# A change to a kernel

A Trainium2 kernel in Tile for eight cores. Each change is traced through the code before it is run; then its result is given, and at the end why.

## The inputs

From the reference program:

~~~python
D_MODEL = 1024
BATCH = 1
SEQ = 128
DEPTH = 4
DEC_BATCH = 1
DEC_SEQ = 512
PAST_LEN = 128
GRID_W = 64
N_MIXERS = 3
N_HEADS = 16
N_KV_HEADS = 4
HEAD_DIM = D_MODEL // N_HEADS
Q_PER_KV = N_HEADS // N_KV_HEADS
QKV_DIM = (N_HEADS + 2 * N_KV_HEADS) * HEAD_DIM
WINDOW = 128
BLOCK = 128
ROPE_THETA = 10000.0
POOL_WINDOWS = (2, 4, 8, 16)
N_POOL_GROUPS = 4
POOL_GROUP_DIM = D_MODEL // N_POOL_GROUPS
N_FFT_GROUPS = 4
FFT_GROUP_DIM = D_MODEL // N_FFT_GROUPS
D_FF = ((8 * D_MODEL // 3 + 127) // 128) * 128
CONV_W = 3
EPS = 1e-6
NEG_INF = -1e30
N_ATTN_LAYERS = (DEPTH + 2) // 3
N_POOL_LAYERS = (DEPTH + 1) // 3
N_FFT_LAYERS = DEPTH // 3
kernel_name = 'hybrid_diffusion_prefix_trunk_step'
_drawn_inputs = setup_float32
def setup_float32(seed: int = 0) -> dict:
    key = jax.random.key(0)
    ks = jax.random.split(key, 24)
    def nrm(k, shape, scale=1.0):
        return jax.random.normal(k, shape, jnp.float32) * scale
    cache_shape = (DEC_BATCH, N_ATTN_LAYERS, PAST_LEN, N_KV_HEADS, HEAD_DIM)
    return {
        'x_prompt': nrm(ks[0], (BATCH, SEQ, D_MODEL)),
        'x_sample': nrm(ks[1], (DEC_BATCH, DEC_SEQ, D_MODEL)),
        'cache_k': nrm(ks[2], cache_shape),
        'cache_v': nrm(ks[3], cache_shape),
        'c': nrm(ks[4], (DEC_BATCH, D_MODEL)),
        'c_ctx': nrm(ks[5], (D_MODEL,)),
        'norm_mix': 1.0 + nrm(ks[6], (DEPTH, D_MODEL), 0.1),
        'norm_ffn': 1.0 + nrm(ks[7], (DEPTH, D_MODEL), 0.1),
        'ada_w': nrm(ks[8], (DEPTH, D_MODEL, 6 * D_MODEL), 0.5 * D_MODEL ** -0.5),
        'ada_b': nrm(ks[9], (DEPTH, 6 * D_MODEL), 0.02),
        'attn_w_qkv': nrm(ks[10], (N_ATTN_LAYERS, D_MODEL, QKV_DIM), D_MODEL ** -0.5),
        'attn_q_norm': 1.0 + nrm(ks[11], (N_ATTN_LAYERS, HEAD_DIM), 0.1),
        'attn_k_norm': 1.0 + nrm(ks[12], (N_ATTN_LAYERS, HEAD_DIM), 0.1),
        'attn_sink': nrm(ks[13], (N_ATTN_LAYERS, N_HEADS)),
        'attn_w_o': nrm(ks[14], (N_ATTN_LAYERS, N_HEADS * HEAD_DIM, D_MODEL), (N_HEADS * HEAD_DIM) ** -0.5),
        'pool_w': nrm(ks[15], (N_POOL_LAYERS, N_POOL_GROUPS, POOL_GROUP_DIM, POOL_GROUP_DIM), POOL_GROUP_DIM ** -0.5),
        'pool_scale': 1.0 + nrm(ks[16], (N_POOL_LAYERS, D_MODEL), 0.1),
        'fnet_w': nrm(ks[17], (N_FFT_LAYERS, D_MODEL, D_MODEL), D_MODEL ** -0.5),
        'ffn_w_in': nrm(ks[18], (DEPTH, D_MODEL, 2 * D_FF), D_MODEL ** -0.5),
        'ffn_conv_w': nrm(ks[19], (DEPTH, CONV_W, 2 * D_FF), CONV_W ** -0.5),
        'ffn_conv_b': nrm(ks[20], (DEPTH, 2 * D_FF), 0.02),
        'ffn_w_out': nrm(ks[21], (DEPTH, D_FF, D_MODEL), D_FF ** -0.5),
    }
def setup_float32(seed=0):
    import zlib
    import numpy as np
    out = dict(_drawn_inputs(seed))
    spreads = {}
    factors = {'cache_k': 3.174, 'attn_q_norm': 8.0, 'attn_sink': 8.0, 'ffn_conv_b': 5.079}
    for name, (base, spread) in spreads.items():
        noise = np.random.default_rng([zlib.crc32(name.encode()), seed]).standard_normal(out[name].shape)
        drawn = base * np.exp(spread * noise) if base else spread * noise
        out[name] = __import__('jax').numpy.asarray(drawn.astype(out[name].dtype))
    for name, factor in factors.items():
        out[name] = (out[name] * factor).astype(out[name].dtype)
    return out
def setup_inputs():
    return {k: jnp.asarray(v).astype(jnp.bfloat16) for k, v in setup_float32(0).items()}
~~~

## The kernel

This version passes the check below. Parts that the changes do not touch are left out, as marked.

~~~python
import math
import numpy as np
import ml_dtypes
from concourse import mybir, bass
M8 = ("core_a", "core_b", "hbm")
ALU = mybir.AluOpType
ACT = mybir.ActivationFunctionType
AX = mybir.AxisListType
BF = mybir.dt.bfloat16
F32 = mybir.dt.float32
I32 = mybir.dt.int32
EPS = 1e-6
P = 128
CH = [(256, 0), (256, 0), (128, 1)]
# ... lines 15 to 80 left out
def kernel(tc, ins, outs):
    nc = tc.nc
    V, S, G, T, SP = nc.vector, nc.scalar, nc.gpsimd, nc.tensor, nc.sync
# ... lines 84 to 89 left out
    with st:
# ... lines 91 to 93 left out
        kp = st.enter_context(tc.sbuf_pool(name="work", bufs=2))
        sp = st.enter_context(tc.sbuf_pool(name="small", bufs=2))
# ... lines 96 to 103 left out
        ident = cp.tile([P, P], BF, name="ident")
        rows = cp.tile([64, P], BF, name="rows")
        scr = cp.tile([P, 8], F32, name="scr")
        V.memset(scr[:, bass.ds(pidv, 1)], 0.0)
        S.dma_start(out=rows[0:8, :], in_=ins["c"].rearrange("b (k p) -> (b k) p", p=P))
        S.dma_start(out=rows[8:16, :], in_=ins["c_ctx"].rearrange("(k p) -> k p", p=P))
        S.dma_start(out=ident[:], in_=tabs["ident"][:, :])
        S.dma_start(out=rows[16:40, :], in_=ins["ada_b"].rearrange("l (t p) -> (l t) p", p=P))
        S.dma_start(out=rows[40:44, :], in_=ins["norm_mix"][:, :])
        S.dma_start(out=rows[44:48, :], in_=ins["norm_ffn"][:, :])
        G.dma_start(out=rows[48:49, :], in_=ins["pool_scale"][:, :])
        adaw = {}
        def load_ada(l, mark=None):
            t = wp.tile([P, 8, 768], BF, name="adaw", tag="adaw", bufs=1)
            src = ins["ada_w"][l].rearrange("(k p) c -> p k c", p=P)
            w = 4 if l else 2
            for h in range(0, 8, w):
                load(t[:, h:h + w], src[:, h:h + w], mark)
            adaw[l] = t
        load_ada(0)
        xin = cp.tile([P, 5, P], BF, name="xin")
        G.dma_start(out=xin[:, 0:4, :], in_=ins["x_sample"][0].rearrange("(t p) c -> p t c", p=P))
        G.dma_start(out=xin[:, 4, :], in_=ins["x_prompt"][0])
# ... lines 127 to 202 left out
        NT = [n // P for n, _ in CH]
# ... lines 204 to 219 left out
        pt = ps([P, 64], BF, "tp", 1)
# ... lines 221 to 224 left out
        S.activation(out=csil[:].rearrange("p k c -> p c k"), in_=cols[:, 0:16].rearrange("p (c k) -> p c k", c=2), func=ACT.Silu)
# ... lines 226 to 228 left out
        def ada(l):
            ms = sp.tile([P, 6, 2], F32, name="ms", tag="ms")
            for h in range(2):
                pa = ps([P, 6, 2], F32, "mm", 3)
                for t in range(6):
                    for k in range(4):
                        T.matmul(pa[:, t, :], lhsT=adaw[l][:, 4 * h + k, t * P:(t + 1) * P], rhs=csil[:, 4 * h + k, :], start=(k == 0), stop=(k == 3))
                trig["ms", l] = V.tensor_tensor(out=ms[:], in0=pa[:], in1=(ms[:] if h else adab[:, l, :].unsqueeze(2).broadcast_to([P, 6, 2])), op=ALU.add)
            trig[l] = bcast(Mb[:, l], ms[:].rearrange("p t c -> p (t c)"), repeat="R p f -> S p R f")
            yield
        def ada_own(l):
            mv = Mb[:, l].rearrange("p r (t c) -> p (r t) c", c=2).rearrange("p (m j) c -> p m j c", m=6)
            o = cp.tile([P, 6, 2], F32, name=f"own{l}")
            V.tensor_copy(o[:].unsqueeze(2), mv[:, :, bass.ds(pidv, 1), :])
            gs = cp.tile([P, 2, 2], F32, name=f"gs{l}")
            for w in range(2):
                V.scalar_tensor_tensor(out=gs[:, w, :], in0=o[:, 3 * w + 1, :], scalar=1.0, in1=cols[:, 40 + 4 * w + l:41 + 4 * w + l].broadcast_to([P, 2]), op0=ALU.add, op1=ALU.mult)
            sh = cp.tile([P, 2, 8, 2], BF, name=f"sh{l}")
            own[l] = (o, gs, sh)
        def ada_shift(l):
            mv = Mb[:, l].rearrange("p r (t c) -> p (r t) c", c=2).rearrange("p (m j) c -> p m j c", m=6)
            V.tensor_copy(own[l][2][:], mv[:, 0::3, :, :])
        for _ in ada(0):
            pass
        xc = [cp.tile([P, n], F32, name=f"x{c}") for c, (n, _) in enumerate(CH)]
        load_rope(trig["ms", 0])
        sq0 = []
        pq0 = ps([P, 8], F32, "sc", 4)
        for c in range(3):
            for i in range(NT[c]):
                t = 2 * c + i
                pt = ps([P, P], BF, "mm", 3)
                T.transpose(pt[:], xin[:, t, :], ident[:])
                (V.tensor_copy if i == 0 else S.copy)(xc[c][:, i * P:(i + 1) * P], pt[:])
            sq = kp.tile([P, CH[c][0]], BF, name=f"sq{c}", tag=f"sq{c}")
            S.activation(out=sq[:], in_=xc[c][:], func=ACT.Square)
            sq0.append(sq)
        for c in range(3):
            for i in range(NT[c]):
# ... lines 268 to 271 left out
        def prep_rope(j):
            g3 = gq8[:, j, :].rearrange("p (h d) -> p h d", h=3)
            V.tensor_copy(g3[:, 0:2, :], gqk[:, j, 0, :].unsqueeze(1).broadcast_to([P, 2, 64]))
            V.tensor_scalar(out=g3[:, 2, :], in0=gqk[:, j, 1, :], scalar1=8.0, scalar2=None, op0=ALU.mult)
            g4 = gq8[:, j, :].rearrange("p (g s e) -> p g s e", s=2, e=16)
            gw = sp.tile([P, 192], BF, name="gw", tag="gw")
            w4 = gw[:].rearrange("p (g s e) -> p g s e", s=2, e=16)
            for s_ in range(2):
                V.tensor_copy(w4[:, :, s_, :], g4[:, :, 1 - s_, :])
            V.tensor_tensor(out=cg[:, j], in0=rope[:, 0].rearrange("p (t f) -> p t f", t=4), in1=gq8[:, j, :].unsqueeze(1).broadcast_to([P, 4, 192]), op=ALU.mult)
            V.tensor_tensor(out=sg_[:, j], in0=rope[:, 1].rearrange("p (t f) -> p t f", t=4), in1=gw[:].unsqueeze(1).broadcast_to([P, 4, 192]), op=ALU.mult)
# ... lines 283 to 285 left out
        def prep_attn():
            V.tensor_copy(sinks[:].unsqueeze(2), sink[:].rearrange("p j (k t) -> p j k t", t=2)[:, :, bass.ds(pidv, 1), :])
            V.tensor_scalar(out=nsink[:], in0=sinks[:], scalar1=-1.0, scalar2=None, op0=ALU.mult)
            for j in range(2):
                G.tensor_copy(ckin[:, j, 1, :], ckin[:, j, 0, :])
                pt = ps([P, P], BF, "tp", 1)
                T.transpose(pt[:], ckin[:, j].rearrange("p a d -> p (a d)"), ident[:])
# ... lines 293 to 295 left out
        def prep_conv():
            pt = ps([P, 3, 32], BF, "tp", 1)
            for t in range(3):
                T.transpose(pt[:, t, :], cw[:, t * P:(t + 1) * P], ident[0:32, 0:32])
# ... lines 300 to 302 left out
        def prep_ffn(l):
            sh = own[l][2]
            pw_ = ps([P, 6, 2], F32, "tp", 1)
            for mt in range(3):
                for h in range(2):
                    for k in range(8):
                        T.matmul(pw_[:, 2 * mt + h, :], lhsT=win[l][:, k, h, mt * P:(mt + 1) * P], rhs=sh[:, 1, k, :], start=(k == 0), stop=(k == 7))
            pad = kp.tile([P, 6, 2], BF, name="pad", tag="pad")
            V.tensor_scalar(out=pad[:], in0=pw_[:], scalar1=-1.0, scalar2=None, op0=ALU.mult)
            cb = kp.tile([P, 6, 2], F32, name="cb", tag="cb")
            cvv = convs[:].rearrange("p t (h l) -> p t h l", h=2)[:, :, :, l].unsqueeze(3).broadcast_to([P, 3, 2, 2])
            cbb = convc[:, :, 24:32].rearrange("p t (h l) -> p t h l", h=2)[:, :, :, l].unsqueeze(3).broadcast_to([P, 3, 2, 2])
            c4 = cb[:].rearrange("p (t h) c -> p t h c", h=2)
            V.tensor_tensor(out=c4, in0=pw_[:].rearrange("p (t h) c -> p t h c", h=2), in1=cvv, op=ALU.mult)
            V.tensor_tensor(out=c4, in0=c4, in1=cbb, op=ALU.add)
            ffc[l] = (pad, cb)
# ... lines 319 to 325 stand in the diff
                    V.tensor_scalar(out=dgs[l][:, 2 * mt + h, i, :], in0=ident[:], scalar1=convc[:, mt, q:q + 1], scalar2=None, op0=ALU.mult)
        bias = {}
        def prep_bias(l, j, conds=(0, 1)):
            sh = own[l][2]
            for cd in conds:
                pb = ps([P, 256], F32, "sc", 4)
                for k in range(8):
                    T.matmul(pb[:], lhsT=sh[:, 0, k, cd:cd + 1].broadcast_to([P, P]), rhs=wqkv[j][:, k, :], start=(k == 0), stop=(k == 7))
                b = kp.tile([P, 256], F32, name="qb", tag=f"rb{cd}", bufs=1)
                V.tensor_copy(b[:], pb[:])
                bias[j, cd] = b
                yield
        Wcs = cp.tile([P, 8, 256], BF, name="Wcs")
        def prep_fft():
            fv = fw[:].rearrange("p (g j) c -> p g j c", j=2)
            wv = Wcs[:].rearrange("p (g t) c -> p g t c", t=2)
            for ct in range(2):
                for s_ in range(2):
                    pf = ps([P, 4, P], F32, "sc", 4)
                    for jt in range(2):
                        T.matmul(pf[:], lhsT=dftD[:, jt, s_, ct * P:(ct + 1) * P], rhs=fv[:, :, jt, :], start=(jt == 0), stop=(jt == 1))
                    V.tensor_copy(wv[:, :, ct, s_ * P:(s_ + 1) * P], pf[:])
                    yield
        fsv = cp.tile([P, 2], F32, name="fsv")
        def prep_fsv(l):
# ... lines 351 to 359 stand in the diff
                try:
                    next(bg[0])
                    n -= 1
                except StopIteration:
                    bg.pop(0)
        def drain():
            while bg:
                fill(1)
        mhalf = cp.tile([P, 8], F32, name="mhalf")
        V.memset(mhalf[:], -0.5)
        def rsqrt(out, v, w):
            G.tensor_tensor(out=out, in0=v, in1=mhalf[:, 0:w], op=ALU.pow)
# ... lines 372 to 374 left out
        def send_a(l, w, c):
            n, cd = CH[c]
            hf = kp.tile([P, WID[c] // 2], F32, name=f"hs{c}", tag=f"hs{c}")
            sq = kp.tile([P, n], BF, name=f"sq{c}", tag=f"sq{c}")
            S.activation(out=sq[:], in_=xc[c][:], func=ACT.Square)
            V.tensor_scalar(out=hf[:].bitcast(BF)[:, 0:n], in0=xc[c][:], scalar1=own[l][1][:, w, cd:cd + 1], scalar2=None, op0=ALU.mult)
            pend[c] = (hf, sq)
        def send_b(c):
            n, cd = CH[c]
            hf, sq = pend[c]
            g = gen[c]
            gen[c] ^= 1
            pq = ps([P, 2], F32, "tp", 1)
            for i in range(NT[c]):
                T.matmul(pq[:, i:i + 1], lhsT=sq[:, i * P:(i + 1) * P], rhs=ones[:], start=True, stop=True)
            V.tensor_scalar(out=hf[:, n // 2:], in0=pq[:, 0:NT[c]], scalar1=EPS / 8, scalar2=None, op0=ALU.add)
            cur[c] = Hb[g][c]
            return bcast(Hb[g][c][:], hf[:], repeat="R p f -> S p R f")
        def recv(c):
            n = CH[c][0]
            Hf = cur[c]
            v = sp.tile([P, NT[c]], F32, name="ssv", tag=f"ssv{c}")
            V.tensor_reduce(out=v[:], in_=Hf[:, :, n // 2:].rearrange("p r t -> p t r"), axis=AX.X, op=ALU.add)
            r = sp.tile([P, NT[c]], F32, name="rr", tag=f"rr{c}")
            rsqrt(r[:], v[:], NT[c])
            return Hf[:].bitcast(BF), r
        def add_x(c, psum, gain):
            V.scalar_tensor_tensor(out=xc[c][:], in0=psum, scalar=gain, in1=xc[c][:], op0=ALU.mult, op1=ALU.add)
        qkT, vt, ys = {}, {}, {}
        def qkv_mm(j, c, H):
            pq = ps([P, NT[c], 256], F32, "mm", 3)
            for i in range(NT[c]):
                for k in range(8):
                    T.matmul(pq[:, i, :], lhsT=H[:, k, i * P:(i + 1) * P], rhs=wqkv[j][:, k, :], start=(k == 0), stop=(k == 7))
            return pq
        class Post:
            def __init__(self, j, c, pqs, r):
                self.j, self.c, self.pqs, self.r = j, c, pqs, r
                self.nt = NT[c]
            def rotate(self):
                j, c, nt = self.j, self.c, self.nt
                cd = CH[c][1]
                self.qf = qf = kp.tile([P, nt, 256], BF, name="qf", tag=f"qf{nt}", bufs=2)
                for i in range(nt):
                    V.scalar_tensor_tensor(out=qf[:, i, :], in0=self.pqs[:, i, :], scalar=self.r[:, i:i + 1], in1=bias[j, cd][:], op0=ALU.mult, op1=ALU.add)
                self.sq = kp.tile([P, nt, 192], F32, name="qsq", tag=("zs0" if c == 0 else "zs1" if c == 1 else "zs2"), bufs=1)
                S.activation(out=self.sq[:], in_=qf[:, :, 0:192], func=ACT.Square)
                self.t1 = t1 = kp.tile([P, nt, 192], BF, name="rt1", tag="rt1", bufs=2)
                if cd == 1:
                    V.tensor_tensor(out=t1[:, 0, :], in0=qf[:, 0, 0:192], in1=gq8[:, j, :], op=ALU.mult)
                else:
                    t2 = kp.tile([P, nt, 192], BF, name="rt2", tag="rt2", bufs=2)
                    V.tensor_tensor(out=t1[:], in0=qf[:, :, 0:192], in1=cg[:, j, 2 * c:2 * c + nt, :], op=ALU.mult)
                    for i in range(nt):
                        for s_ in range(2):
                            q4 = qf[:, i, 0:192].rearrange("p (g s e) -> p g s e", s=2, e=16)
                            o4 = t2[:, i].rearrange("p (g s e) -> p g s e", s=2, e=16)
                            sn = sg_[:, j, 2 * c + i, :].rearrange("p (g s e) -> p g s e", s=2, e=16)
                            V.tensor_tensor(out=o4[:, :, s_, :], in0=q4[:, :, 1 - s_, :], in1=sn[:, :, s_, :], op=ALU.mult)
                    V.tensor_tensor(out=t1[:], in0=t1[:], in1=t2[:], op=ALU.add)
            def norms(self):
                nt = self.nt
                v = sp.tile([P, nt * 3], F32, name="qv", tag=f"qv{nt}")
# ... lines 438 to 452 stand in the diff
                    G.tensor_copy(self.kvs[:, 64:128], qf[:, 0, 192:256])
# ... lines 454 to 459 stand in the diff
                T.transpose(pt[:, 0:128], qk[:, i, 0:128], ident[:])
                T.transpose(pt[:, 128:256], qk[:, i, 128:256], ident[:])
                t = kp.tile([P, 256], BF, name="qkT", tag=f"qkT{2 * c + i}", bufs=1)
                (V.tensor_copy if i == 0 else S.copy)(t[:], pt[:])
                qkT[2 * c + i] = t
        def at_keys(j, t):
# ... lines 466 to 474 left out
        os_t = {}
        def at_mm(j, t):
# ... lines 477 to 479 left out
            for h in range(2):
                hs = slice(64 * h, 64 * h + 64)
                sc = ps([P, nk * P], F32, "sc", 4)
                for a, (kt, _, mk) in enumerate(keys):
                    T.matmul(sc[:, a * P:(a + 1) * P], lhsT=qkT[t][hs, 0:128], rhs=kt[hs, :], start=True, stop=(mk is None))
                    if mk is not None:
                        T.matmul(sc[:, a * P:(a + 1) * P], lhsT=ident[:], rhs=masks[:, mk, :], start=False, stop=True)
                scs.append(sc)
            att[t] = dict(keys=keys, scs=scs)
        def at_max(j, t):
            d = att[t]
            nk = len(d["keys"])
            mx = sp.tile([P, 2], F32, name="mx", tag="mx")
            nm = sp.tile([P, 2], F32, name="nm", tag="nm", bufs=3)
            d["es"] = es = sp.tile([P, 2], F32, name="es", tag="es", bufs=3)
            d["den"] = den = sp.tile([P, 2], F32, name="den", tag="den", bufs=3)
            d["prs"] = []
            for h in range(2):
                V.tensor_reduce(out=mx[:, h:h + 1], in_=d["scs"][h][:], axis=AX.X, op=ALU.max)
                V.scalar_tensor_tensor(out=nm[:, h:h + 1], in0=mx[:, h:h + 1], scalar=ys[t][1][:, h:h + 1], in1=nsink[:, j, h:h + 1], op0=ALU.mult, op1=ALU.min)
                pr = kp.tile([P, 512], BF, name="pr", tag="pr", bufs=4)
                S.activation(out=pr[:, 0:nk * P], in_=d["scs"][h][:], func=ACT.Exp, bias=nm[:, h:h + 1], scale=ys[t][0][:, h:h + 1], accum_out=den[:, h:h + 1])
                d["prs"].append(pr)
            V.tensor_tensor(out=es[:], in0=sinks[:, j, :], in1=nm[:], op=ALU.add)
        def at_exp(t):
            S.activation(out=att[t]["es"][:], in_=att[t]["es"][:], func=ACT.Exp)
        def at_pt(t):
            d = att[t]
            nk = len(d["keys"])
            d["pT"] = []
            for h in range(2):
                pt = ps([P, 512], BF, "mm", 3)
                for a in range(nk):
                    T.transpose(pt[:, a * P:(a + 1) * P], d["prs"][h][:, a * P:(a + 1) * P], ident[:])
                pT = kp.tile([P, 512], BF, name="pT", tag="pT", bufs=3)
                (V.tensor_copy if h == 0 else S.copy)(pT[:, 0:nk * P], pt[:, 0:nk * P])
                d["pT"].append(pT)
        def at_pv(t):
# ... lines 518 to 520 left out
            po = ps([P, P], F32, "mm", 3)
            for h in range(2):
                for a, (_, vv, _m) in enumerate(d["keys"]):
                    T.matmul(po[:, 64 * h:64 * h + 64], lhsT=d["pT"][h][:, a * P:(a + 1) * P], rhs=vv, start=(a == 0), stop=(a == nk - 1))
            V.tensor_tensor(out=den[:], in0=den[:], in1=es[:], op=ALU.add)
            V.reciprocal(den[:], den[:])
            on = kp.tile([P, P], BF, name="on", tag="on")
            V.tensor_tensor(out=on[:].rearrange("p (h d) -> p h d", h=2), in0=po[:].rearrange("p (h d) -> p h d", h=2), in1=den[:].unsqueeze(2).broadcast_to([P, 2, 64]), op=ALU.mult)
            d["on"] = on
# ... lines 530 to 536 stand in the diff
            if i == NT[c] - 1:
                bcast(Ob[c][:], os_t[c][:], repeat="R p f -> S p R f")
        def wo_mm(j, c):
            pm_ = ps([P, CH[c][0]], F32, "mm", 3)
# ... lines 541 to 627 stand in the diff
            at_mm(j, 4)
            at_max(j, 4)
            at_exp(4)
            yield
            at_pt(4)
            yield
# ... lines 634 to 639 stand in the diff
            pm_ = wo_mm(j, 2)
            add_x(2, pm_[:], own[l][0][:, 2, 1:2])
            send_a(l, 1, 2)
            for i_out, off in ((2, 0), (3, 64)):
                SP.dma_start(out=outs[i_out][0, j], in_=KV[j][:].rearrange("p (g b) f -> p g b f", b=2)[:, :, 0, off:off + 64])
            yield
            send_b(2)
            yield
        def tok_mm(H, i, W, w, r, t, eng):
# ... lines 649 to 655 stand in the diff
                V.tensor_scalar(out=y[:, 0:w], in0=py[:], scalar1=r[:, i:i + 1], scalar2=None, op0=ALU.mult)
            return y
        MS = (("mm", 3), ("sc", 4))
        gp = cp.tile([P, 2], F32, name="gp")
        def pool_mm(c, ys):
            po = ps([P, CH[c][0]], F32, "mm", 3)
            if c == 2:
                T.matmul(po[:], lhsT=ys[4][:, 0:P], rhs=pm[:, 2048:2176], start=True, stop=True)
            else:
                tin = (0, 1, 2) if c == 0 else (1, 2, 3)
                for a, t in enumerate(tin):
                    T.matmul(po[:], lhsT=ys[t][:, 0:P], rhs=pm[:, 512 * t + 256 * c:512 * t + 256 * c + 256], start=(a == 0), stop=(a == 2))
            return po
        def fft_mm(c, ys):
            po = ps([P, CH[c][0]], F32, "mm", 3)
            if c == 2:
                for s_ in range(2):
                    T.matmul(po[:], lhsT=ys[4][:, s_ * P:(s_ + 1) * P], rhs=dftL[:, 4096 + 128 * s_:4224 + 128 * s_], start=(s_ == 0), stop=(s_ == 1))
            else:
                for t in range(4):
                    for s_ in range(2):
                        off = (t * 2 + s_) * 512 + 256 * c
                        T.matmul(po[:], lhsT=ys[t][:, s_ * P:(s_ + 1) * P], rhs=dftL[:, off:off + 256], start=(t == 0 and s_ == 0), stop=(t == 3 and s_ == 1))
            return po
        def fft_shift(l, c):
            cd = CH[c][1]
            if c != 1:
                V.scalar_tensor_tensor(out=xc[c][:, 0:1], in0=fsv[:, cd:cd + 1], scalar=own[l][0][:, 2, cd:cd + 1], in1=xc[c][:, 0:1], op0=ALU.mult, op1=ALU.add)
        MIX = {1: (pool_mm, Wp, 128), 2: (fft_mm, Wcs, 256)}
        def mix_s(l):
            mm, W, w = MIX[l]
            if l == 1:
                V.tensor_scalar(out=gp[:], in0=own[l][0][:, 2, :], scalar1=cols[:, 48:49], scalar2=None, op0=ALU.mult)
# ... lines 689 to 704 stand in the diff
                fft_shift(l, 2)
            gain = gp[:, 1:2] if l == 1 else own[l][0][:, 2, 1:2]
            H, r = recv(2)
            ys = {4: tok_mm(H, 0, W, w, r, 4, 0)}
            yield
            po = mm(2, ys)
            add_x(2, po[:], gain)
            send_a(l, 1, 2)
            yield
            sent[0] = send_b(2)
            yield
        sent = [None]
        us = [cp.tile([P, 6, 514], BF, name="us0"), cp.tile([P, 6, 130], BF, name="us1")]
# ... lines 718 to 734 stand in the diff
                self.n, self.cd = CH[c]
# ... lines 736 to 743 stand in the diff
                H = cur[self.c][:].bitcast(BF)
                pu = ps([P, self.n], F32, *MS[m % 2])
                for k in range(8):
                    i = T.matmul(pu[:], lhsT=win[self.l][:, k, m % 2, (m // 2) * P:(m // 2 + 1) * P], rhs=H[:, k, 0:self.n], start=(k == 0), stop=(k == 7))
                if m < 1:
                    self.late.append((m, pu))
                elif m == 1:
                    pr = ps([P, self.n], F32, "mm", 3)
                    for e in range(2):
                        T.matmul(pr[:], lhsT=onesb[:], rhs=self.D[:, e].rearrange("p t q -> p (t q)"), start=(e == 0), stop=(e == 1))
                    S.copy(self.rb[:], pr[:])
# ... lines 755 to 760 left out
        def conv(l, c, mt):
            n, cd = CH[c]
            base = 1 + (256 if c == 1 else 0)
            pad, cb = ffc[l]
            dg = dgs[l]
            pc = ps([P, 2, n], F32, "sc", 4)
            for h in range(2):
                m = 2 * mt + h
                for i in range(3):
                    T.matmul(pc[:, h, :], lhsT=dg[:, m, i, :], rhs=us[cd][:, m, base - 1 + i:base - 1 + i + n], start=(i == 0), stop=(i == 2))
            sg = kp.tile([P, 256], BF, name="sg", tag="sg", bufs=2)
            S.activation(out=sg[:, 0:n], in_=pc[:, 0, :], func=ACT.Silu, bias=cb[:, 2 * mt, cd:cd + 1])
            V.scalar_tensor_tensor(out=acts[c][:, mt, :], in0=pc[:, 1, :], scalar=cb[:, 2 * mt + 1, cd:cd + 1], in1=sg[:, 0:n], op0=ALU.add, op1=ALU.mult)
        zs_t = {}
        def down(l, c, mo):
            n, cd = CH[c]
            if mo == 0:
                zs_t[c] = kp.tile([P, 8, n], BF, name="zs", tag=f"zs{c}", bufs=1)
            pd = ps([P, n], F32, *MS[mo % 2])
            for kk in range(3):
                kpn = P if kk < 2 else 96
                T.matmul(pd[:], lhsT=wout[l][0:kpn, kk, mo * P:(mo + 1) * P], rhs=acts[c][0:kpn, kk, :], start=(kk == 0), stop=(kk == 2))
            (S.copy if mo % 2 else V.tensor_copy)(zs_t[c][:, mo, :], pd[:])
            if mo == 7:
                bcast(Zb[c][:], zs_t[c][:], rearrange="R p S f -> S p R f")
        def zsum(l, c):
            n, cd = CH[c]
            pz = ps([P, n], F32, "mm", 3)
            for k in range(8):
                T.matmul(pz[:], lhsT=ident[:], rhs=Zb[c][:, k, :], start=(k == 0), stop=(k == 7))
# ... lines 791 to 815 stand in the diff
                if m == 3:
                    conv(l, 0, 0)
                elif m == 5:
                    conv(l, 0, 1)
            conv(l, 0, 2)
            fill(1)
            conv(l, 1, 0)
            fill(1)
            conv(l, 1, 1)
            fill(1)
            for mo in range(4):
                down(l, 0, mo)
            fill(1)
            conv(l, 1, 2)
# ... lines 830 to 864 stand in the diff
            for mt in range(3):
                conv(l, 2, mt)
                yield
            for mo in range(0, 8, 2):
                down(l, 2, mo)
                down(l, 2, mo + 1)
                yield
        def z_p(l):
            zsum(l, 2)
            send_a(l + 1, 0, 2)
            yield
            send_b(2)
            yield
        def store(c):
            cd = CH[c][1]
            for i in range(NT[c]):
                t = 2 * c + i
                pt = ps([P, P], F32, "mm", 3)
                T.transpose(pt[:], xc[c][:, i * P:(i + 1) * P], identf[:])
                ft = kp.tile([P, P], BF, name="ft", tag="ft")
                (V.tensor_copy if i == 0 else S.copy)(ft[:], pt[:])
                F = Ob[c][:].rearrange("p a b -> p (a b)")[:, i * 1024:(i + 1) * 1024]
                bcast(F.rearrange("p (r f) -> p r f", r=8), ft[:], repeat="R p f -> S p R f")
                dst = outs[1][0, t * P:(t + 1) * P, :] if cd == 0 else outs[0][0]
                SP.dma_start(out=dst, in_=F)
        def nop(n):
            for i in range(n):
                yield
        ada_own(0)
        for c, (n, cd) in enumerate(CH):
            hf = kp.tile([P, WID[c] // 2], F32, name=f"hs{c}", tag=f"hs{c}")
            V.tensor_scalar(out=hf[:].bitcast(BF)[:, 0:n], in0=xc[c][:], scalar1=own[0][1][:, 0, cd:cd + 1], scalar2=None, op0=ALU.mult)
            V.tensor_scalar(out=hf[:, n // 2:], in0=pq0[:, 2 * c:2 * c + NT[c]], scalar1=EPS / 8, scalar2=None, op0=ALU.add)
            gen[c] ^= 1
            cur[c] = Hb[0][c]
            mk = bcast(Hb[0][c][:], hf[:], repeat="R p f -> S p R f")
            if c == 0:
                first = mk
        ada_shift(0)
        for _ in prep_bias(0, 0, (0,)):
            pass
        load_small(first)
        prep_rope(0)
        load_wo(0, mk)
        load_conv(mk)
        load_ffn(0, mk)
        load_ada(1, mk)
# ... lines 912 to 918 stand in the diff
            prep_rope(1)
            yield
        def hk0(m):
            load_ffn(1, m)
        def ld0():
            load_ada(2, sent[0])
            yield
# ... lines 926 to 939 stand in the diff
        def late2():
# ... lines 941 to 953 stand in the diff
~~~

## The check

Each version is built for the chip and then run in the instruction-level simulator with its race detector on. The run must end, and the outputs must be finite and agree with the reference within bounds. A version can fail by a data race, a semaphore race, a deadlock, NaN or inf, wrong values, a read of memory that it has not written, or a refusal by the build. The simulator fills memory that was never written with NaN and refuses most reads of bytes that still belong to an earlier tile. Tile gives a tile its slot at its first write; tiles of one tag take their slots in the order in which the code first writes them, while other ready work may be reordered; a deadlock over slots is found when the kernel is built. The race detector takes semaphore waits and drains, with what follows from them, as order. Queue order serves between TensorE's matmuls and transposes, except in the row-tile case below; on another engine it does not order a compute instruction's write after an earlier compute instruction's read, whatever the distance. It also counts as data races, when nothing orders them, two engines on one PSUM bank and 32-partition quadrant, reads included; two matmuls from different row tiles of one tiling mode into one bank and quadrant; and two Pool instructions in which different Q7 cores both read or both write the same 16 partitions, the cores being counted from each operand's start partition. A wait on an engine's compute instruction covers its earlier compute instructions. Most reads of SBUF or PSUM bytes last written under another tensor's name are refused, padding included.

## Change 1, to the kernel above

~~~diff
--- before.py
+++ after.py
@@ -319,7 +319,7 @@
         dgs = {}
         def prep_dg(l, mt):
             if mt == 0:
-                dgs[l] = kp.tile([P, 6, 3, P], BF, name="dg", tag="dg", bufs=1)
+                dgs[l] = kp.tile([P, 6, 3, P], BF, name="dg", tag="dg", bufs=2)
             for h in range(2):
                 for i in range(3):
                     q = 12 * h + 3 * l + i
@@ -351,9 +351,9 @@
             pv = ps([P, 2], F32, "tp", 1)
             for k in range(8):
                 T.matmul(pv[:], lhsT=Wcs[:, k, 0:P], rhs=own[l][2][:, 0, k, :], start=(k == 0), stop=(k == 7))
-            yield
             for cd, L in ((0, 512), (1, 128)):
                 V.tensor_scalar(out=fsv[:, cd:cd + 1], in0=pv[:, cd:cd + 1], scalar1=math.sqrt(L / 256), scalar2=None, op0=ALU.mult)
+            yield
         bg = []
         def fill(n):
             while n > 0 and bg:
@@ -438,15 +438,17 @@
                 V.tensor_reduce(out=v[:].rearrange("p (t h) -> p t h", t=nt), in_=self.sq[:].rearrange("p t (h d) -> p t h d", h=3), axis=AX.X, op=ALU.add)
                 V.tensor_scalar(out=v[:], in0=v[:], scalar1=64 * EPS, scalar2=None, op0=ALU.add)
                 self.ri = kp.tile([P, nt, 3], F32, name="qr", tag=f"qr{self.c}")
-                rsqrt(self.ri[:].rearrange("p t h -> p (t h)"), v[:], nt * 3)
+                v3 = v[:].rearrange("p (t h) -> p t h", h=3)
+                m3 = mhalf[:, 0:2 * nt].rearrange("p (t h) -> p t h", t=nt)
+                G.tensor_tensor(out=self.ri[:, :, 2:3], in0=v3[:, :, 2:3], in1=m3[:, :, 0:1], op=ALU.pow)
+                G.tensor_tensor(out=self.ri[:, :, 0:2], in0=v3[:, :, 0:2], in1=m3, op=ALU.pow)
                 self.qk = kp.tile([P, nt, 256], BF, name="qk", tag=f"qk{nt}", bufs=2)
                 S.copy(self.qk[:, :, 0:128], self.t1[:, :, 0:128])
             def scale(self):
                 c, nt, qk, ri, qf = self.c, self.nt, self.qk, self.ri, self.qf
                 for i in range(nt):
                     V.tensor_scalar(out=qk[:, i, 128:256].rearrange("p (a d) -> p a d", a=2), in0=self.t1[:, i, 128:192].unsqueeze(1).broadcast_to([P, 2, 64]), scalar1=ri[:, i, 2:3], scalar2=None, op0=ALU.mult)
-                yn = kp.tile([P, nt, 2], F32, name="yn", tag=f"yn{c}")
-                V.tensor_scalar(out=yn[:], in0=ri[:, :, 0:2], scalar1=-1.0, scalar2=None, op0=ALU.mult)
+                yn = self.yn = kp.tile([P, nt, 2], F32, name="yn", tag=f"yn{c}")
                 if c == 2:
                     self.kvs = kp.tile([P, 128], BF, name="kvs", tag="kvs")
                     G.tensor_copy(self.kvs[:, 0:64], qk[:, 0, 128:192])
@@ -454,6 +456,8 @@
                 for i in range(nt):
                     vt[2 * c + i] = qf[:, i, 192:256]
                     ys[2 * c + i] = (ri[:, i, 0:2], yn[:, i, :])
+            def negate(self):
+                V.tensor_scalar(out=self.yn[:], in0=self.ri[:, :, 0:2], scalar1=-1.0, scalar2=None, op0=ALU.mult)
         def qkv_tr(c, qk):
             for i in range(NT[c]):
                 pt = ps([P, 256], BF, "mm", 3)
@@ -530,7 +534,7 @@
         def at_out(t):
             c, i = (t // 2, t % 2)
             if i == 0:
-                os_t[c] = kp.tile([P, CH[c][0]], BF, name="os", tag=f"os{c}")
+                os_t[c] = kp.tile([P, CH[c][0]], BF, name="os", tag=f"os{c}", bufs=1)
             pt = ps([P, P], BF, "tp", 1)
             T.transpose(pt[:], att[t]["on"][:], ident[:])
             V.tensor_copy(os_t[c][:, i * P:(i + 1) * P], pt[:])
@@ -541,87 +545,84 @@
             for k in range(8):
                 T.matmul(pm_[:], lhsT=wo[j][:, k, :], rhs=Ob[c][:, k, :], start=(k == 0), stop=(k == 7))
             return pm_
-        def attn_s(l, j):
+        def attn_s(l, j, F):
             g = own[l][0][:, 2, 0:1]
             H0, r0 = recv(0)
+            a = Post(j, 0, qkv_mm(j, 0, H0), r0)
+            fill(F[0])
             H1, r1 = recv(1)
-            if j == 0:
-                prep_rope(0)
-            a = Post(j, 0, qkv_mm(j, 0, H0), r0)
             b = Post(j, 1, qkv_mm(j, 1, H1), r1)
-            fill(1)
+            fill(F[1])
             a.rotate()
             a.norms()
+            S.activation(out=scr[:, 1:2], in_=mhalf[:, 0:1], func=ACT.Exp)
             b.rotate()
-            S.activation(out=scr[:, 1:2], in_=mhalf[:, 0:1], func=ACT.Exp)
             if j == 0:
                 prep_attn()
             a.scale()
             b.norms()
+            fill(F[2])
             qkv_tr(0, a.qk)
             at_mm(j, 0)
-            fill(1)
+            fill(F[3])
             b.scale()
+            a.negate()
             at_max(j, 0)
             at_exp(0)
             qkv_tr(1, b.qk)
-            if j == 0:
-                fill(1)
+            fill(F[4])
             at_mm(j, 1)
+            b.negate()
             at_max(j, 1)
             at_exp(1)
             at_pt(0)
             at_mm(j, 2)
-            fill(1)
+            fill(F[5])
             at_max(j, 2)
             at_exp(2)
             at_pt(1)
             at_pv(0)
-            if j == 1:
-                fill(1)
+            fill(F[6])
             at_mm(j, 3)
             at_max(j, 3)
             at_exp(3)
             at_pt(2)
             at_pv(1)
             at_out(0)
-            if j == 1:
-                fill(1)
+            fill(F[7])
             at_out(1)
             at_pv(2)
             at_pt(3)
-            if j == 1:
-                fill(1)
+            fill(F[8])
             at_out(2)
             at_pv(3)
             if j == 0:
                 prep_conv()
             at_out(3)
-            fill(1)
+            fill(F[9])
             pa = wo_mm(j, 0)
             add_x(0, pa[:], g)
             send_a(l, 1, 0)
-            prep_dg(l, 0)
-            fill(1)
+            fill(F[10])
             send_b(0)
+            fill(F[11])
             pb = wo_mm(j, 1)
-            fill(1)
             add_x(1, pb[:], g)
             send_a(l, 1, 1)
-            prep_dg(l, 1)
-            drain()
+            prep_ffn(l)
             send_b(1)
+            prep_dg(l, 0)
         def attn_p(j):
             H, r = recv(2)
-            if j == 0:
-                for _ in prep_bias(0, 0, (1,)):
-                    pass
+            for _ in prep_bias(3 * j, j, (1,)):
+                pass
             p = Post(j, 2, qkv_mm(j, 2, H), r)
             yield
             p.rotate()
             p.norms()
             yield
             p.scale()
+            p.negate()
             yield
             qkv_tr(2, p.qk)
             yield
@@ -634,6 +635,7 @@
             at_pv(4)
             yield
             at_out(4)
+            yield
             bcast(KV[j][:], p.kvs[:], repeat="R p f -> S p R f")
             yield
         def out_p(l, j):
@@ -649,7 +651,7 @@
             py = ps([P, w], F32, *MS[t % 2])
             for k in range(8):
                 T.matmul(py[:], lhsT=H[:, k, i * P:(i + 1) * P], rhs=W[:, k, :], start=(k == 0), stop=(k == 7))
-            y = kp.tile([P, 256], BF, name="y", tag=f"y{t}", bufs=1)
+            y = kp.tile([P, 256], BF, name="y", tag=("pT" if t == 4 else "pr"), bufs=(3 if t == 4 else 4))
             if eng == 0:
                 S.activation(out=y[:, 0:w], in_=py[:], func=ACT.Copy, scale=r[:, i:i + 1])
             else:
@@ -689,16 +691,27 @@
             else:
                 fft_shift(l, 0)
             gain = gp[:, 0:1] if l == 1 else own[l][0][:, 2, 0:1]
-            hr = [recv(0), recv(1)]
-            ys = {t: tok_mm(hr[t // 2][0], t % 2, W, w, hr[t // 2][1], t, t % 2) for t in range(4)}
+            ys = {}
+            H, r = recv(0)
+            for t in range(2):
+                ys[t] = tok_mm(H, t, W, w, r, t, t % 2)
+            fill(2)
+            H, r = recv(1)
+            for t in range(2):
+                ys[2 + t] = tok_mm(H, t, W, w, r, 2 + t, t % 2)
             fill(1)
-            for c in range(2):
-                po = mm(c, ys)
-                add_x(c, po[:], gain)
-                send_a(l, 1, c)
+            po = mm(0, ys)
+            add_x(0, po[:], gain)
+            send_a(l, 1, 0)
+            po = mm(1, ys)
+            send_b(0)
+            add_x(1, po[:], gain)
+            send_a(l, 1, 1)
             fill(1)
-            send_b(0)
             send_b(1)
+            prep_ffn(l)
+            prep_dg(l, 0)
+            fill(2)
         def mix_p(l):
             mm, W, w = MIX[l]
             if l == 2:
@@ -718,17 +731,6 @@
         acts = [cp.tile([P, 3, CH[c][0]], BF, name=f"act{c}") for c in range(3)]
         def edges(l, cd):
             V.tensor_copy(us[cd][:, :, 0::us[cd].shape[2] - 1], ffc[l][0][:, :, cd:cd + 1].broadcast_to([P, 6, 2]))
-        def scale_diag(c):
-            H, r = recv(c)
-            rh = sp.tile([P, NT[c]], BF, name="rh", tag=f"rh{c}")
-            V.tensor_copy(rh[:], r[:])
-            rl = sp.tile([P, NT[c]], F32, name="rl", tag=f"rl{c}")
-            V.tensor_tensor(out=rl[:], in0=r[:], in1=rh[:], op=ALU.subtract)
-            D = kp.tile([P, 2, NT[c], P], BF, name="rD", tag=f"zs{c}", bufs=1)
-            for e, sc in enumerate((r, rl)):
-                for i in range(NT[c]):
-                    V.tensor_scalar(out=D[:, e, i, :], in0=ident[:], scalar1=sc[:, i:i + 1], scalar2=None, op0=ALU.mult)
-            return H, D
         class Up:
             def __init__(self, l, c):
                 self.l, self.c = l, c
@@ -736,8 +738,18 @@
                 self.base = 1 + (256 if c == 1 else 0)
                 self.rb = kp.tile([P, self.n], F32, name="rb", tag=f"rb{c}", bufs=1)
                 self.late = []
+            def norm(self):
+                self.r = recv(self.c)[1]
             def diag(self):
-                self.D = scale_diag(self.c)[1]
+                c, r = self.c, self.r
+                rh = sp.tile([P, NT[c]], BF, name="rh", tag=f"rh{c}")
+                V.tensor_copy(rh[:], r[:])
+                rl = sp.tile([P, NT[c]], F32, name="rl", tag=f"rl{c}")
+                V.tensor_tensor(out=rl[:], in0=r[:], in1=rh[:], op=ALU.subtract)
+                self.D = kp.tile([P, 2, NT[c], P], BF, name="rD", tag=f"zs{c}", bufs=1)
+                for e, sc in enumerate((r, rl)):
+                    for i in range(NT[c]):
+                        V.tensor_scalar(out=self.D[:, e, i, :], in0=ident[:], scalar1=sc[:, i:i + 1], scalar2=None, op0=ALU.mult)
             def evac(self, m, pu):
                 V.tensor_tensor(out=us[self.cd][:, m, self.base:self.base + self.n], in0=pu[:], in1=self.rb[:], op=ALU.mult)
             def step(self, m):
@@ -791,25 +803,27 @@
             add_x(c, pz[:], own[l][0][:, 5, cd:cd + 1])
         def ffn_s(l, up_bg, tail_bg, hook=None, mid=None):
             u0, u1 = Up(l, 0), Up(l, 1)
-            if l in (1, 2):
-                prep_dg(l, 0)
-            u0.diag()
-            prep_ffn(l)
+            u0.norm()
             for m in range(6):
+                if m == 1:
+                    u0.diag()
                 i = u0.step(m)
-                if m == 0 and hook:
-                    hook(i)
-                if m == 2:
-                    u1.diag()
+                if m == 0:
+                    if hook:
+                        hook(i)
                     bg.extend(up_bg)
-                    if l in (1, 2):
-                        prep_dg(l, 1)
-                if m == 3:
-                    prep_dg(l, 2)
+                if m == 1:
+                    u1.norm()
                 if m > 1:
                     fill(1)
+                if m == 3:
+                    u1.diag()
+                if m == 4:
+                    prep_dg(l, 1)
             for m in range(6):
                 u1.step(m)
+                if m == 1:
+                    prep_dg(l, 2)
                 if m == 2:
                     edges(l, 0)
                 fill(1)
@@ -830,35 +844,39 @@
             fill(1)
             for mo in range(4, 8):
                 down(l, 0, mo)
-            drain()
-            if mid:
+            if l < 3:
+                drain()
                 mid()
+                bg.extend(tail_bg)
             for mo in range(8):
                 down(l, 1, mo)
-            bg.extend(tail_bg)
+                if mo == 5 and l < 3:
+                    fill(1)
             zsum(l, 0)
             if l == 3:
+                fill(1)
+                store(0)
                 fill(2)
-                store(0)
-                fill(4)
                 zsum(l, 1)
-                fill(2)
+                fill(1)
                 store(1)
                 drain()
                 return
             send_a(l + 1, 0, 0)
+            fill(1)
+            send_b(0)
             fill(2)
-            send_b(0)
-            fill(4)
             zsum(l, 1)
             send_a(l + 1, 0, 1)
+            fill(1)
+            send_b(1)
             fill(2)
-            send_b(1)
-            drain()
         def ffn_p(l):
             edges(l, 1)
             u = Up(l, 2)
+            u.norm()
             u.diag()
+            yield
             for m in range(6):
                 u.step(m)
                 yield
@@ -912,7 +930,7 @@
         load_pool(mk)
         load_fft(mk)
         bg.append(attn_p(0))
-        attn_s(0, 0)
+        attn_s(0, 0, (0, 1, 0, 1, 1, 1, 0, 0, 1, 0, 1, 1))
         def prep0():
             prep_pool()
             yield
@@ -926,14 +944,14 @@
         def out_p0():
             yield from out_p(0, 0)
             sent[0] = None
-        ffn_s(0, [out_p(0, 0), ada(1), prep0()], [ffn_p(0)], hk0, lambda: ((ada_own(1), ada_shift(1)), load_ada(2, mk)))
+        ffn_s(0, [nop(1), out_p(0, 0), ada(1), prep0()], [ffn_p(0)], hk0, lambda: ((ada_own(1), ada_shift(1)), load_ada(2, mk)))
         mix_s(1)
         def hk1(m):
             load_ffn(2, m)
         def late1():
             load_ada(3, sent[0])
             yield
-        ffn_s(1, [z_p(0), ada(2), nop(3), mix_p(1), late1()], [ffn_p(1), prep_fft(), prep_fsv(2)], hk1, lambda: (ada_own(2), ada_shift(2)))
+        ffn_s(1, [z_p(0), ada(2), nop(3), mix_p(1), late1()], [prep_fft(), prep_fsv(2), ffn_p(1)], hk1, lambda: (ada_own(2), ada_shift(2)))
         mix_s(2)
         def hk2(m):
             load_ffn(3, m)
@@ -941,13 +959,13 @@
             load_qkv(1, sent[0])
             load_wo(1, sent[0])
             yield
-        ffn_s(2, [z_p(1), ada(3), nop(3), mix_p(2), late2()], [ffn_p(2), prep_bias(3, 1)], hk2, lambda: (ada_own(3), ada_shift(3)))
-        bg.extend([z_p(2), attn_p(1)])
-        attn_s(3, 1)
+        ffn_s(2, [z_p(1), ada(3), nop(3), mix_p(2), late2()], [prep_bias(3, 1, (0,)), ffn_p(2)], hk2, lambda: (ada_own(3), ada_shift(3)))
+        bg.extend([nop(2), z_p(2), nop(3), attn_p(1)])
+        attn_s(3, 1, (1, 3, 4, 2, 1, 1, 1, 1, 2, 2, 1, 1))
         def last():
             yield from ffn_p(3)
             zsum(3, 2)
             yield
             store(2)
             yield
-        ffn_s(3, [out_p(3, 1)], [last()])
+        ffn_s(3, [out_p(3, 1), nop(3), last()], [])
~~~

### Trace

1. The hunks in order.
   - `dg` goes from `bufs=1` to `bufs=2`.
   - `prep_fsv` yields after its write instead of before.
   - `norms` splits the Pool `pow` in two; `yn` is written in the new `negate`.
   - `os` goes to `bufs=1`.
   - `attn_s` takes fill counts `F`; it loses `drain()` and the second `prep_rope(0)`, and gains `prep_ffn` and `prep_dg(l, 0)`.
   - `attn_p` makes its own cd=1 bias and yields before the KV `bcast`.
   - `y` moves to tags `pr` and `pT`.
   - `mix_s` is interleaved with fills. `scale_diag` becomes `norm` plus `diag`.
   - `ffn_s` ends without `drain()`, so `ffn_p(l)` runs on into the next layer.
   - The background lists are re-ordered.

2. dg and space. One `dg` buffer is 6*3*128*2 = 4608 B. `os` gives back 512+512+256 = 1280 B and the five `y` tags 5*512 = 2560 B, so growth is about 768 B. The other allocations are left out, so no total can be formed.

3. `prep_fsv`. `fsv` is read by `fft_shift(2, 0)` at the head of `mix_s(2)`. In `ffn_s(1)` the tail gives 1+1+2+1+2 = 7 yields: `prep_fft` takes 4, `prep_fsv` 1, `ffn_p(1)` 2. The V writes now stand before that fifth yield, so `fsv` and `Wcs` are written in time; the old yield position would also have been resumed, by the sixth.

4. The split `pow`. For nt=2, `v3` is [P,2,3] and `m3` is `mhalf[:, 0:4]` as [P,2,2]; `m3[:, :, 0:1]` matches `[P,2,1]`. For nt=1 the shapes are [P,1,1] and [P,1,2]. Together the two writes cover `ri` columns 0 to 2. All operands are in SBUF and start at partition 0, so both instructions give each Q7 core the same 16 partitions. Does Pool read PSUM? No: `v` comes from the small pool.

5. `yn`. `ys[t][1]` is handed out in `scale`, before any write. Its readers are in `at_max`. Tiles 0 and 1 belong to chunk 0: `a.negate()` precedes `at_max(j, 0)`. Tiles 2 and 3 belong to chunk 1: `b.negate()` precedes `at_max(j, 1)`, hence `at_max(j, 2)`. For tile 4, `p.negate()` follows `p.scale()`. No read comes before the write.

6. `prep_rope(0)`. The main sequence still calls it after `load_small(first)`, so `gq8`, `cg` and `sg_` have a writer before `a.rotate()`.

7. Attention j=0. `attn_p` has nine yields here: bias and qkv, rotate, scale, transposes, scores, `at_pt`, `at_pv`, `at_out`, KV. `F` sums to 7, so `at_out(4)` and the KV `bcast` remain. They are first in `bg`, ahead of `nop(1)` and `out_p(0, 0)`, which reads `Ob[2]` and `KV[0]`. At F[1] the "mm" tag holds the pqs of a, b and p, all three banks. Does anything need a fourth before a release? The next user is `qkv_tr(0)`, after `a.rotate()` and `b.rotate()` have read theirs. Only p's stays held, until F[3]. `rt1` has two slots: p's tile takes a's, whose last readers, `a.norms` and `a.scale`, are earlier.

8. `pT` with three slots: `at_pt(1)` needs a fourth tile before `at_pv(0)` stands in the code. Its slot comes from `at_pv(0)`, which needs only earlier `pT` tiles and one "mm" bank; at most one `pt` waits on the copy, so two banks remain for `po`. The cycle does not close.

9. Layer handover 0 to 1. `ffn_p` has 1+6+3+4 = 14 yields. `ffn_s(0)` does 7 and `mix_s(1)` does 2+1+1+2 = 6, leaving the last `down` pair in `ffn_s(1)`. It stays ahead of `z_p(0)` in the list, so `zsum` of chunk 2 follows `bcast(Zb[2])`. `dgs[0]` is read while `dgs[1]` is written: the second slot closes that. `pad` and `cb` have two slots by `bufs=2` of the pool.

10. Handover 1 to 2. `ffn_p(1)` has done diag and step 0, then six more in `mix_s(2)`; conv 1, conv 2 and four downs remain. Step 0's `pu` is held in one "mm" bank across `tok_mm`; step 1 needs a further "mm" for `pr`, and the third serves `py`. `hk2` asks for the weights of layer 3 while `wout[1]` has reads to come; a slot there is released by those matmuls, none of which needs the load. The body of `load_ffn` is left out.

11. Handover 2 to 3. The tail does the bias and six yields of `ffn_p(2)`; eight remain. `F` sums to 20: F[0] to F[2] finish the eight, then `nop(2)`, `z_p(2)`, `nop(3)`, and five `attn_p(1)` steps. `bias[1, 0]` exists before `a.rotate()`. `rb0` and `rb1` are shared with `Up`: `rb1` is taken by the cd=1 bias at F[8], read at F[9], and rewritten by `Up(3, 1)` afterwards. `zs2` goes `rD`, `zs`, then `qsq` of p, in that order. `dgs[3]` takes the slot of `dgs[1]`, whose readers were drained in `ffn_s(2)` before `mid()`.

12. Layer 3. `bg` holds four `attn_p(1)` yields, then `out_p`, `nop(3)`, `last()`. The fills at m=2..5 finish attention and the six of the u1 loop reach `ffn_p(3)`'s diag, after `out_p`'s `send_b(2)`. `prep_dg(3, 2)` at u1's m=1 precedes every conv. The final `drain()` runs `store(2)`.

13. `Up`. `u0.norm()` comes first and `u0.diag()` at m=1 before `step(1)`, which reads `self.D`. `u1.norm()` runs at m=1, `u1.diag()` at m=3, before u1's steps. `ffn_p` calls both. `self.r` is always set.

14. `y` on `pr`: four live tiles, four slots, and attention 0 is drained by then. The 512-byte `y` fits a 1024-byte slot; for l=1 only columns 0 to 127 are written and `ys[t][:, 0:P]` read.

15. Broadcast buffers. Could a peer's send land in `Hb[g][2]` while the delayed `ffn_p` still reads it? A peer's next send to that generation follows a `z_p`, which needs this core's `Zb[2]`, made from those very reads. `Zb[2]` is guarded by the following `Hb` exchange in the same manner. The semaphores inside `bcast` are left out.

16. No fault was found. The riskiest new access is `ffn_p(l)` reading `dgs[l]` while the next layer's diagonals are written; `tag="dg", bufs=2` closes it, with FIFO order of `bg` for the rest. The forecast is a pass, with residual risk in space and in slot order that cannot be summed.

Verdict before the run: it passes the check (chance of passing: 77 in 100).

### Result

The version passed the check.

## Why change 1 passed

A near version deadlocked:

~~~text
concourse.bass_interp.DeadlockException: Deadlock detected!
Tile ps_tp_2146 (needed by I-2147, InstMatmult from kernel.py::389) is waiting for a slot of tag 'tp' of pool 'psum' (bufs=1); all of that tag's slots are held by ps_tp_2137.
If the tiles on a line above must be live at the same time, raise bufs= for their tag or give some of them another tag.
Core 0, ins I-2148, InstMatmult from kernel.py::389 deadlocked waiting for instruction I-2147, InstMatmult from kernel.py::389 to start in instruction I-2148
Core 0, ins I-2149, InstTensorScalarPtr from kernel.py::390 deadlocked waiting for instruction I-2147, InstMatmult from kernel.py::389 to complete in instruction I-2149
[cut]
~~~

From that version to this one:

~~~diff
--- before.py
+++ after.py
@@ -352,7 +352,7 @@
             for k in range(8):
                 T.matmul(pv[:], lhsT=Wcs[:, k, 0:P], rhs=own[l][2][:, 0, k, :], start=(k == 0), stop=(k == 7))
-            yield
             for cd, L in ((0, 512), (1, 128)):
                 V.tensor_scalar(out=fsv[:, cd:cd + 1], in0=pv[:, cd:cd + 1], scalar1=math.sqrt(L / 256), scalar2=None, op0=ALU.mult)
+            yield
         bg = []
         def fill(n):
~~~

The place that could break is `prep_fsv`, whose `pv` sits in tag "tp" with a single buffer. In the tail of `ffn_s(1)` four fills go to `prep_fft`; the fifth, the `fill(1)` before `send_b(1)`, meets its end and starts `prep_fsv(2)`. `send_b(1)` then takes "tp" for `pq`.

In the passing version both `V.tensor_scalar(out=fsv...` readers are written before that `yield`, so `pv` is read before `pq` is first written.

In the near version the yield stood between the matmuls and the readers. `send_b(1)` was written first, and the readers came only with the sixth fill. The message fits. Counted from the hunk headers, lines 389 and 390 are the matmul and the `hf` write of `send_b`. The first matmul waits for the "tp" slot held by `ps_tp_2137`, and the second matmul and the TensorScalarPtr wait for the first. Eight numbers lie between `ps_tp_2137` and `ps_tp_2146`, as many as `pv` has matmuls, so the holder is `pv`. TensorE waits for the slot, the `hf` write on VectorE waits for TensorE, and the readers that free the slot are written after it on VectorE. The message is cut before it prints that last wait.

The rule comes from the message and the code: a one-slot tile should get its last reader before the next tile of its tag is written, for a reader written later can stand behind work that waits for the slot.

The kernel before the change had the same yield but put `ffn_p(1)` first. Its eight fills all went there, and `drain()` ran `prep_fsv` with nothing between.

On a chip. No chip run of this version is shown, and a pass in the simulator leaves that open.

The trace in hindsight. The forecast was right, but the decisive slot was missed. Step 3 counts the fills correctly (7 = 4 + 1 + 2) and asks only whether `fsv` is written in time. Its "would also have been resumed, by the sixth" leaves out that `send_b(1)` stands between the fifth and sixth fills and needs the only "tp" slot; the near version deadlocked there.

Step 16 names `dgs` as riskiest; the near run points to `pv`. Step 9 is wrong that `dgs[0]` is read while `dgs[1]` is written: the third convolution of `ffn_p(0)` comes with the first `fill(1)` of `mix_s(1)`, before `prep_dg(1, 0)`. Only the handover from layer 1 to 2 has that overlap, since all three convolutions of `ffn_p(1)` come after `prep_dg(2, 0)`. Step 1 is wrong that `attn_s` gains `prep_dg(l, 0)`: the call was there and is moved.

The other counts hold when redone: 768 B, nine yields against 7, 14 against 13, 20 fills, four remaining yields. Step 8 tests this kind of hazard for `pT`, and the pass agrees.

Steps 2, 10 and 15 rest on left-out lines. The pass settles space and slots for the build; the order inside `bcast` is settled only for the simulator.

To carry over. When generators filled between other work are re-ordered or lose their drain, check at each yield whether a PSUM tile of a one-buffer tag is still unread, and which tile of that tag the foreground writes before the generator resumes.
